# A change to a kernel

A Trainium2 kernel in Tile. Each change is traced through the code before it is run; then its result is given, and at the end why.

## The inputs

From the reference program:

~~~python
D_MODEL = 1024
BATCH = 1
SEQ = 256
DEPTH = 1
HEAD_DIM = 64
FOX_HEADS = 8
NSA_HEADS = 8
NSA_KV_GROUPS = 2
NSA_HPG = NSA_HEADS // NSA_KV_GROUPS
FOX_WIDTH = FOX_HEADS * HEAD_DIM
NSA_WIDTH = NSA_HEADS * HEAD_DIM
NSA_KV_WIDTH = NSA_KV_GROUPS * HEAD_DIM
CMP_BLOCK = 32
CMP_STRIDE = 16
SEL_BLOCK = 64
SEL_TOPN = 16
WINDOW = 512
FOX_Q_BLOCK = 128
NSA_Q_BLOCK = 64
REL_BUCKETS = 32
REL_MAX_DIST = 128
N_EXPERTS = 32
TOP_K = 4
D_EXPERT = D_MODEL
SWIGLU_LIMIT = 7.0
SWIGLU_ALPHA = 1.702
MOE_BLOCK = 256
RMS_EPS = 1e-6
NEG = -1e30
BIG = 1e9
IN_SIZES = (FOX_WIDTH, FOX_WIDTH, FOX_WIDTH, FOX_HEADS, NSA_WIDTH,
            NSA_KV_WIDTH, NSA_KV_WIDTH, NSA_KV_WIDTH, NSA_KV_WIDTH, NSA_KV_WIDTH, NSA_KV_WIDTH,
            3 * NSA_HEADS, D_MODEL, D_MODEL)
IN_WIDTH = sum(IN_SIZES)
kernel_name = "hybrid_fox_nsa_moe_block"
_drawn_inputs = setup_inputs
def setup_inputs(seed: int = 0) -> dict:
    key = jax.random.key(seed)
    ks = jax.random.split(key, 32)
    f32 = jnp.float32
    L, D, E, F = DEPTH, D_MODEL, N_EXPERTS, D_EXPERT
    def nrm(k, shape, s):
        return jax.random.normal(k, shape, f32) * s
    return {
        "x": nrm(ks[0], (BATCH, SEQ, D), 1.0),
        "c": nrm(ks[1], (BATCH, D), 1.0),
        "w_ada": nrm(ks[2], (L, D, 6 * D), 0.5 * D ** -0.5),
        "b_ada": nrm(ks[3], (L, 6 * D), 0.02),
        "g_mix_pre": 1.0 + nrm(ks[4], (L, D), 0.05),
        "g_mix_post": 1.0 + nrm(ks[5], (L, D), 0.05),
        "w_in": nrm(ks[6], (L, D, IN_WIDTH), D ** -0.5),
        "b_forget": jax.random.uniform(ks[7], (L, FOX_HEADS), f32, 3.0, 6.0),
        "pe_k": nrm(ks[8], (L, CMP_BLOCK, HEAD_DIM), 0.5),
        "pe_v": nrm(ks[9], (L, CMP_BLOCK, HEAD_DIM), 0.5),
        "w_cmp_k": nrm(ks[10], (L, CMP_BLOCK * HEAD_DIM, HEAD_DIM), (CMP_BLOCK * HEAD_DIM) ** -0.5),
        "w_cmp_v": nrm(ks[11], (L, CMP_BLOCK * HEAD_DIM, HEAD_DIM), (CMP_BLOCK * HEAD_DIM) ** -0.5),
        "w_fox_proj": nrm(ks[12], (L, FOX_WIDTH, D), FOX_WIDTH ** -0.5),
        "w_nsa_proj": nrm(ks[13], (L, NSA_WIDTH, D), NSA_WIDTH ** -0.5),
        "w_mix_out": nrm(ks[14], (L, D, D), D ** -0.5),
        "rel_bias": nrm(ks[15], (REL_BUCKETS, NSA_HEADS), 0.5),
        "g_ffn_pre": 1.0 + nrm(ks[16], (L, D), 0.05),
        "g_ffn_post": 1.0 + nrm(ks[17], (L, D), 0.05),
        "w_router": nrm(ks[18], (L, D, E), D ** -0.5),
        "b_router": nrm(ks[19], (L, E), 0.01),
        "w_gate": nrm(ks[20], (L, E, D, F), D ** -0.5),
        "b_gate": nrm(ks[21], (L, E, F), 0.01),
        "w_up": nrm(ks[22], (L, E, D, F), D ** -0.5),
        "b_up": nrm(ks[23], (L, E, F), 0.01),
        "w_down": nrm(ks[24], (L, E, F, D), F ** -0.5),
        "b_down": nrm(ks[25], (L, E, D), 0.01),
    }
def setup_inputs(seed=0):
    import zlib
    import numpy as np
    out = dict(_drawn_inputs(seed))
    spreads = {}
    factors = {'pe_k': 8.0,
     'g_ffn_post': 4.176,
     'b_router': 3.065,
     'b_gate': 8.0,
     'b_up': 8.0,
     'b_down': 8.0}
    for name, (base, spread) in spreads.items():
        noise = np.random.default_rng([zlib.crc32(name.encode()), seed]).standard_normal(out[name].shape)
        drawn = base * np.exp(spread * noise) if base else spread * noise
        out[name] = __import__('jax').numpy.asarray(drawn.astype(out[name].dtype))
    for name, factor in factors.items():
        out[name] = (out[name] * factor).astype(out[name].dtype)
    return out
~~~

## The kernel

This version passes the check below. Parts that the changes do not touch are left out, as marked.

~~~python
import math
from contextlib import ExitStack
import numpy as np
import concourse.bass as bass
import concourse.tile as tile
from concourse import mybir
from concourse._compat import with_exitstack
F32 = mybir.dt.float32
F32R = mybir.dt.float32r
BF = mybir.dt.bfloat16
I32 = mybir.dt.int32
U32 = mybir.dt.uint32
AF = mybir.ActivationFunctionType
OP = mybir.AluOpType
AX = mybir.AxisListType
ET = mybir.EngineType
S, D = 256, 1024
KT = D // 128
NE, TOPK = 32, 4
NBUCKET, MAXDIST = 32, 128
NEG = -1e30
EPS = 1e-6
LIMIT, ALPHA = 7.0, 1.702
CH = 64
C_ID, C_IOTA, C_SLOT, C_ES, C_QM, C_NP = 0, 128, 256, 259, 291, 297
C_U, C_CM, C_BD, C_RV, C_HS, C_FL, C_NF = 0, 128, 384, 392, 394, 402, 530
P_C, P_BADA, P_GPRE, P_GPOST, P_GFPRE, P_GFPOST, P_PEK, P_PEV, P_BF, P_BR, P_N = (
# ... lines 28 to 58 left out
def block_kernel(ctx: ExitStack, tc: tile.TileContext, consts_d, buck_d, params_d, relb_d, x_d, xT_d, wada_d, win_d,
                 wc_d, wfox_d, wnsa_d, wmix_d, wr_d, bias_d, wg_d, wu_d, wd_d, out_d):
    nc = tc.nc
    PS = bass.MemoryType.PSUM
    pers = ctx.enter_context(tc.tile_pool(name="pers", bufs=1, side="left"))
    pz = ctx.enter_context(tc.tile_pool(name="two", bufs=1, side="left"))
    A_BUFS, B_BUFS, C_BUFS, SPLITS = 7, 5, 3, 3
    poolA = ctx.enter_context(tc.tile_pool(name="strA", bufs=A_BUFS, side="left"))
    ring = [(poolA, "wa")] * A_BUFS
    ring_pos = [0]
    def stream(src, cut=False):
        pool, tag = ring[ring_pos[0] % len(ring)]
        ring_pos[0] += 1
        t = pool.tile([128, 2048], F32, name=tag, tag=tag, **({"bufs": SPLITS} if tag == "sp" else {}))
        n, cols = src.shape[1], src.shape[2]
        v = t[:, :n * cols].rearrange("p (a b) -> p a b", a=n)
        if cut:
            nc.sync.dma_start(v[:, :n // 2, :], src[:, :n // 2, :])
            nc.sync.dma_start(v[:, n // 2:, :], src[:, n // 2:, :])
        else:
            nc.sync.dma_start(v, src)
        return v
    frA = ctx.enter_context(ExitStack())
    fa = frA.enter_context(tc.tile_pool(name="frA", bufs=1, side="right"))
    frC = ctx.enter_context(ExitStack())
    fc = frC.enter_context(tc.tile_pool(name="frC", bufs=1, side="right"))
    frB = ctx.enter_context(ExitStack())
    fb = frB.enter_context(tc.tile_pool(name="frB", bufs=1, side="right"))
    frP = ctx.enter_context(ExitStack())
    pp = frP.enter_context(tc.tile_pool(name="psF", bufs=1, space=PS))
    par = pers.tile([128, P_N], F32, name="par")
    nc.sync.dma_start(par, params_d)
    cst = pers.tile([128, C_NP], F32, name="cst")
    nc.sync.dma_start(cst, consts_d[:, :C_NP])
    xt = pers.tile([128, 2, D], F32, name="xt")
    nc.sync.dma_start(xt, x_d.rearrange("(i p) d -> p i d", p=128))
    ident = cst[:, C_ID:C_ID + 128]
    iota1 = cst[:, C_IOTA:C_IOTA + 128]
    def load_ada(v, qs=range(4)):
        src = wada_d.rearrange("(n p) k -> p n k", p=128)
        for q in qs:
            ada_w[v, q] = stream(src[:, 8 * v + 2 * q:8 * v + 2 * q + 2, :])
    ada_w = {}
    buck = fb.tile([32, 768], F32, name="buck", tag="L3p", bufs=2)
    nc.sync.dma_start(buck, buck_d)
    relb = fb.tile([32, 8], F32, name="relb")
# ... lines 105 to 112 left out
    cstF = fa.tile([128, C_NF], F32, name="cstF")
    ucum = cstF[:, C_U:C_U + 128]
    def ps_pj(name="pj"):
        return pp.tile([128, 512], F32, name=name, tag="pj", bufs=2)
    def ps_s(name="sS"):
        return pp.tile([128, 2, 512], F32, name=name, tag="sS", bufs=2)
    def ps_t(name="pT"):
        return pp.tile([128, 512], F32, name=name, tag="pT", bufs=1)
    def ps_o(name="pO"):
        return pp.tile([128, 512], F32, name=name, tag="pO", bufs=1)
    small = pers
    def rsqrt(v, name):
        w = pers.tile([128, 4], F32, name=name)
        wi = w.bitcast(I32)
        nc.vector.tensor_scalar(w[:, 0:1], v[:, 0:1], 1.0 / D, EPS, op0=OP.mult, op1=OP.add)
        nc.vector.scalar_tensor_tensor(w[:, 0:1], v[:, 1:2], 1.0 / D, w[:, 0:1], op0=OP.mult, op1=OP.add)
        nc.vector.tensor_scalar(wi[:, 1:2], wi[:, 0:1], 1, None, op0=OP.arith_shift_right)
        nc.vector.tensor_scalar(wi[:, 2:3], wi[:, 1:2], -1.0, float(0x5f3759df), op0=OP.mult, op1=OP.add)
        nc.vector.tensor_scalar(w[:, 0:1], w[:, 0:1], -0.5, None, op0=OP.mult)
        y, t = w[:, 2:3], w[:, 3:4]
        for _ in range(3):
            nc.vector.tensor_scalar(t, w[:, 0:1], y, y, op0=OP.mult, op1=OP.mult)
            nc.vector.tensor_scalar(y, t, 1.5, y, op0=OP.add, op1=OP.mult)
        return y
    def square_sum(src, scr, ss):
        nc.scalar.activation(scr, src, AF.Square, accum_out=ss)
    ones = fa.tile([128, 128], F32, name="ones")
    nc.gpsimd.memset(ones, 1.0)
    scol = pers.tile([128, 8], F32, name="scol")
    nc.scalar.activation(scol, par[:, P_C:P_C + 8], AF.Sigmoid)
    nc.vector.tensor_tensor(scol, par[:, P_C:P_C + 8], scol, op=OP.mult)
    cb_ = pers.tile([128, D], F32, name="cbc")
    for b in range(2):
        ps = ps_pj("cbp")
# ... lines 147 to 149 left out
    xn = fc.tile([128, 4, D], F32, name="xn", tag="mg")
    xn = [xn[:, i, :] for i in range(2)]
    ss = pers.tile([128, 2, 2], F32, name="xss")
# ... lines 153 to 160 left out
    rrev = fb.tile([8, 384], F32, name="rrev", tag="p0", bufs=2)
# ... lines 162 to 164 left out
    adaT = pers.tile([128, 48], F32, name="adaT")
    def ada(v, qs=range(4)):
        for q in qs:
            for r in range(2):
                n = 8 * v + 2 * q + r
                w = ada_w[v, q][:, r, :]
                nc.vector.tensor_tensor_reduce(out=w, in0=w, in1=cb_, scale=1.0,
                                               scalar=par[:, P_BADA + n:P_BADA + n + 1], op0=OP.mult, op1=OP.add,
                                               accum_out=adaT[:, n:n + 1])
    SH1, SC1, GA1, SH2, SC2, GA2 = (adaT[:, 8 * i:8 * i + 8] for i in range(6))
    a1 = pers.tile([128, KT], F32, name="a1")
    def win_src(c0, cols, h):
        return win_d.rearrange("(k p) c -> p k c", p=128)[:, 4 * h:4 * h + 4, c0:c0 + cols]
    BLK = [("fk", 1312, 512), ("fq", 1824, 512),
           ("fv", 2336, 512), ("mf0", 2848, 512), ("mf1", 3360, 512), ("mn0", 3872, 512), ("mn1", 4384, 512)]
    blk_w = {}
    def load_blk(i):
        nm, c0, cols = BLK[i]
        blk_w[nm] = [stream(win_src(c0, cols, h)) for h in range(2)]
# ... lines 184 to 187 left out
    biasf = pers.tile([96, D], F32, name="biasf")
    nc.sync.dma_start(biasf, bias_d)
    wr = fa.tile([128, KT, 32], F32, name="wr")
    nc.sync.dma_start(wr, wr_d.rearrange("p (k e) -> p k e", k=KT))
    hhi = pz.tile([128, KT, S], F32R, name="hhi", tag="hzh")
    hlo = pz.tile([128, KT, S], F32R, name="hlo", tag="hzl")
    def split(w, n, cols):
        t = pz.tile([128, 2, 1024], F32R, name="wsp", tag="sp", bufs=SPLITS)
        hi, lo = t[:, 0, :], t[:, 1, :]
        hv = hi[:, :n * cols].rearrange("p (a b) -> p a b", a=n)
        lv = lo[:, :n * cols].rearrange("p (a b) -> p a b", a=n)
        nc.scalar.copy(hv, w)
        nc.vector.tensor_tensor(lv, w, hv.bitcast(F32), op=OP.subtract)
        return hv, lv
    def mm_T(ps, q, hv, lv):
        for k2 in range(2):
            kt = 2 * q + k2
            for ct in range(4):
                o = ps[ct // 2][:, (ct % 2) * 256:(ct % 2 + 1) * 256]
                c = slice(ct * 128, (ct + 1) * 128)
                nc.tensor.matmul(o, hv[:, k2, c], hhi[:, kt, :], start=(kt == 0 and ct % 2 == 0), stop=False,
                                 skip_group_check=True)
                nc.tensor.matmul(o, hv[:, k2, c], hlo[:, kt, :], start=False, stop=False, skip_group_check=True)
                nc.tensor.matmul(o, lv[:, k2, c], hhi[:, kt, :], start=False, stop=(kt == KT - 1),
                                 skip_group_check=True)
    def mm_N(ps, q, hv, lv):
        cols = hv.shape[2]
        for k2 in range(2):
            kt = 2 * q + k2
            for i in range(2):
                t = slice(i * 128, (i + 1) * 128)
                nc.tensor.matmul(ps[i][:, :cols], hhi[:, kt, t], hv[:, k2, :], start=(kt == 0), stop=False)
                nc.tensor.matmul(ps[i][:, :cols], hlo[:, kt, t], hv[:, k2, :], start=False, stop=False)
                nc.tensor.matmul(ps[i][:, :cols], hhi[:, kt, t], lv[:, k2, :], start=False, stop=(kt == KT - 1))
    def pairs(ps):
        return [ps[b].rearrange("p (a t) -> p a t", a=2) for b in range(2)]
    def proj_T(ws, evac):
        ps = [ps_pj("pjT") for _ in range(2)]
        for q in range(4):
            mm_T(ps, q, *split(ws[q // 2][:, 2 * (q % 2):2 * (q % 2) + 2, :], 2, 512))
        for b, v in enumerate(pairs(ps)):
            evac(b, v)
    def proj_N(ws, evac):
        ps = [ps_pj("pjN") for _ in range(2)]
        for q in range(4):
            mm_N(ps, q, *split(ws[q // 2][:, 2 * (q % 2):2 * (q % 2) + 2, :], 2, 512))
        for i in range(2):
            evac(i, ps[i])
    ps_small = [ps_pj("pjN") for _ in range(2)]
    ps_cmp, ps_nq = [[t[:, b, :] for b in range(2)] for t in (ps_s("pjC"), ps_s("pjQ"))]
    for q in range(4):
# ... lines 239 to 248 left out
        for k2 in range(2):
            kt = 2 * q + k2
            src = pt[:, k2 * 256:(k2 + 1) * 256]
            f = fb.tile([128, S], F32, name="hf", tag="p1", bufs=2)
# ... lines 253 to 258 left out
    BT = fb.tile([128, 8, 256], F32, name="BT")
# ... lines 260 to 264 left out
    vs = fb.tile([128, 2, 128], F32, name="vs")
    vw = fb.tile([128, 2, 128], F32, name="vw")
    zf = fb.tile([128, 2, 8], F32, name="zf")
    zg = fb.tile([128, 2, 24], F32, name="zg")
    def ev_small(i, ps):
        nc.vector.tensor_copy(vs[:, i, :], ps[:, 0:128])
        nc.scalar.copy(vw[:, i, :], ps[:, 128:256])
        nc.vector.tensor_tensor(zf[:, i, :], ps[:, 256:264], par[:, P_BF:P_BF + 8], op=OP.add)
        nc.vector.tensor_copy(zg[:, i, :], ps[:, 264:288])
    for i in range(2):
        ev_small(i, ps_small[i])
    lf = fb.tile([128, 2, 8], F32, name="lf")
    nc.scalar.activation(lf, zf, AF.Abs)
    nc.scalar.activation(lf, lf, AF.Exp, scale=-1.0)
    gts = fb.tile([128, 2, 24], F32, name="gts")
# ... lines 280 to 283 left out
    lf4 = fb.tile([128, 2, 4, 32], F32, name="lf4")
# ... lines 285 to 292 left out
    cumf = fb.tile([128, S], F32, name="cumf", tag="p1", bufs=2)
    XC = fb.tile([128, S], BF, name="XC")
    xt2 = fb.tile([128, S], BF, name="xt2", tag="p1", bufs=2)
# ... lines 296 to 300 left out
    hs = pers.tile([128, 8], BF, name="hs")
    nc.vector.tensor_copy(hs, cstF[:, C_HS:C_HS + 8])
    hsn = pers.tile([128, 8], BF, name="hsn")
    nc.vector.tensor_scalar(hsn, cstF[:, C_HS:C_HS + 8], -1.0, None, op0=OP.mult)
    xpk = fb.tile([128, 16, 2, 16], F32, name="xpk", tag="p0", bufs=2)
    xpv = fb.tile([128, 16, 2, 16], F32, name="xpv", tag="p0", bufs=2)
    nc.gpsimd.memset(xpk, 0.0)
    nc.gpsimd.memset(xpv, 0.0)
    ks = fb.tile([128, S], F32, name="ks")
    kw = fb.tile([128, S], F32, name="kw")
# ... lines 311 to 326 left out
    kcb = fb.tile([128, 2, 16], F32, name="kcb")
# ... lines 328 to 334 left out
    vbd = fb.tile([128, 8, 64], F32, name="vbd")
# ... lines 336 to 343 left out
    qn = fb.tile([128, 4, S], F32, name="qn")
    def ev_scale(dst):
        def f(b, ps):
            nc.scalar.mul(dst[:, 2 * b:2 * b + 2, :], ps, 0.125)
        return f
    def ev_copy(dst):
        def f(b, ps):
            nc.vector.tensor_copy(dst[:, 2 * b:2 * b + 2, :], ps)
        return f
    for b, v in enumerate(pairs(ps_nq)):
        ev_scale(qn)(b, v)
    qf = fb.tile([128, 4, S], F32, name="qf")
    kf = fb.tile([128, 4, S], F32, name="kf")
    vf = fb.tile([128, 2, 512], F32, name="vf")
    load_blk(0)
    proj_T(blk_w["fk"], ev_copy(kf))
    cb = fb.tile([128, 2, 4, 2, 16], F32, name="cb")
# ... lines 361 to 369 left out
    lc = fb.tile([128, 16, 16], F32, name="lc")
    nc.vector.tensor_tensor(lc, psc[:, :256].rearrange("p (a c) -> p a c", c=16),
                            cb.rearrange("p i j g c -> p (i j g) c"), op=OP.add)
    mc = fb.tile([128, 16], F32, name="mc")
# ... lines 374 to 387 left out
    pcT = fb.tile([128, S], F32, name="pcT_s")
    nc.scalar.copy(pcT, ppc[:, :S])
    y_hi, y_lo = {}, {}
    for br in ("n", "f"):
        y_hi[br] = fc.tile([128, 4, S], F32R, name="yhi" + br)
        y_lo[br] = fc.tile([128, 4, S], F32R, name="ylo" + br)
    def scores(q, k, sps, extra=None):
        for i, o, n in ((1, 0, 256), (0, 256, 128)):
            for g in range(2):
                h = slice(64 * g, 64 * g + 64)
                nc.tensor.matmul(sps[:, g, o:o + n], q[h, i * 128:(i + 1) * 128], k[h, 0:n], start=(i == 1),
                                 stop=(extra is None), skip_group_check=True)
        if extra is not None:
            extra(sps)
    def softmax(sps, bias, gate):
        L = fb.tile([128, 2, 384], F32, name="L", tag="L3p", bufs=2)
        m = fb.tile([128, 2, 2], F32, name="m", tag="m", bufs=3)
        s = fb.tile([128, 2, 2], F32, name="s", tag="s", bufs=3)
# ... lines 406 to 419 left out
    def attend(L, v, ops, first, last):
# ... lines 421 to 424 left out
        p0 = fb.tile([128, 2, 256], F32, name="p0", tag="p0", bufs=2)
# ... lines 426 to 429 left out
        p1 = fb.tile([128, 2, 128], F32, name="p1", tag="p1", bufs=2)
# ... lines 431 to 437 left out
    def y_out(br, j, ops):
        nc.scalar.copy(y_hi[br][:, j, :], ops[:, :S])
        nc.vector.tensor_tensor(y_lo[br][:, j, :], ops[:, :S], y_hi[br].bitcast(F32)[:, j, :], op=OP.subtract)
    def nsa_pair(j):
        ops = ps_o("nO")
        nc.tensor.matmul(ops[:, :S], vbd[:, 2 * j:2 * j + 2, :].rearrange("p g d -> p (g d)"), pcT, start=True, stop=False,
                         skip_group_check=True)
        for b, (k, v) in enumerate(((ks, vs), (kw, vw))):
            sps = ps_s("nS")
            scores(qn[:, j, :], k, sps)
            L = softmax(sps, lambda g: BT[:, 4 * g + j, :], gj[:, :, j, :, 1 + b])
            attend(L, lambda g, kt: v[:, kt, 64 * g:64 * g + 64], ops, False, b == 1)
        y_out("n", j, ops)
    cm = cstF[:, C_CM:C_CM + 256]
    def fox_pair(j):
        def decay(sps):
            for g in range(2):
                h = 2 * j + g
                for i, o, n in ((1, 0, 256), (0, 256, 128)):
                    nc.tensor.matmul(sps[:, g, o:o + n], hsn[:, h:h + 1].to_broadcast([128, 128]), XC[:, 0:n],
                                     start=False, stop=False, skip_group_check=True)
                    nc.tensor.matmul(sps[:, g, o:o + n], XC[:, i * 128:(i + 1) * 128],
                                     hs[:, h:h + 1].to_broadcast([128, n]), start=False, stop=True,
                                     skip_group_check=True)
# ... lines 462 to 464 left out
        L = softmax(sps, lambda g: cm, None)
        attend(L, lambda g, kt: vf[:, kt, (2 * j + g) * 64:(2 * j + g + 1) * 64], ops, True, True)
        y_out("f", j, ops)
    mg = fc.tile([128, 16, S], F32, name="mg", tag="mg")
    def ev_mg(c):
        def f(b, ps):
            (nc.scalar.copy if b else nc.vector.tensor_copy)(mg[:, 4 * c + 2 * b:4 * c + 2 * b + 2, :], ps)
        return f
# ... lines 473 to 486 left out
    def ev_fv(i, ps):
        (nc.scalar.copy if i else nc.vector.tensor_copy)(vf[:, i, :], ps)
# ... lines 489 to 496 left out
    poolB = ctx.enter_context(tc.tile_pool(name="strB", bufs=B_BUFS, side="left", reuse_waits="tile"))
    ring_pos[0] = 0
    ring[:] = [(poolA, "wa")] * 6 + [(poolB, "wb")] * 2
    def rows_src(w, k0, n):
        return w.rearrange("(k p) c -> p k c", p=128)[:, k0:k0 + n, :]
# ... lines 502 to 506 left out
    zhi = pz.tile([128, KT, S], F32R, name="zhi", tag="hzh")
    zlo = pz.tile([128, KT, S], F32R, name="zlo", tag="hzl")
    gp1 = pers.tile([128, KT], F32, name="gp1")
    nc.vector.tensor_tensor(gp1, GA1, par[:, P_GPOST:P_GPOST + 8], op=OP.mult)
    a2 = pers.tile([128, KT], F32, name="a2")
    nc.vector.tensor_scalar(a2, SC2, 1.0, None, op0=OP.add)
    nc.vector.tensor_tensor(a2, a2, par[:, P_GFPRE:P_GFPRE + 8], op=OP.mult)
    G1 = fa.tile([128, D], F32, name="G1")
# ... lines 515 to 548 left out
    wr2 = fa.tile([128, KT, 32], F32, name="wr2")
# ... lines 550 to 556 left out
    rcs = pers.tile([128, 1], F32, name="rcs")
# ... lines 558 to 560 left out
    rcb = pers.tile([128, 32], F32, name="rcb")
    nc.vector.tensor_tensor(rcb, prc[:, 0:32], par[:, P_BR:P_BR + 32], op=OP.add)
    def route(src, h, i, buf, acc):
        pt = ps_pj("nT")
        for g in range(4):
            nc.tensor.transpose(pt[:, g * 128:(g + 1) * 128], src[:, g * 128:(g + 1) * 128], ident)
        nc.scalar.copy(buf, pt)
        for g in range(4):
            nc.tensor.matmul(acc[32 * g:32 * g + 32, i * 128:(i + 1) * 128], wr2[:, 4 * h + g, :],
                             buf[:, g * 128:(g + 1) * 128], start=(h == 0 and i == 0), stop=(h == 1),
                             skip_group_check=True, tile_position=(0, 32 * g))
    def gather_groups(acc, pool, name):
        rpart = pool.tile([128, S], F32, name=name)
        nc.scalar.copy(rpart, acc[:, :S])
        pl = ps_o(name)
        for i in range(2):
            nc.tensor.matmul(pl[:, i * 32:i * 32 + 32], rpart[:, i * 128:(i + 1) * 128], cst[:, C_ES:C_ES + 32],
                             start=True, stop=True)
        return pl
    frD = ctx.enter_context(ExitStack())
    fd = frD.enter_context(tc.tile_pool(name="frD", bufs=1, side="right", reuse_waits="tile"))
# ... lines 582 to 586 left out
    xlg = pers.tile([128, 2, 32], F32, name="xlg")
# ... lines 588 to 590 left out
    poolC = ctx.enter_context(tc.tile_pool(name="strC", bufs=C_BUFS, side="left", reuse_waits="tile"))
    frE = ctx.enter_context(ExitStack())
    fe = frE.enter_context(tc.tile_pool(name="frE", bufs=1, side="right", reuse_waits="tile"))
    mx = [ps_s("mix") for _ in range(2)]
    mgs = [fe.tile([128, 2, 512], F32, name=f"mgs{h}") for h in range(2)]
    ss = pers.tile([128, 2, 2], F32, name="mss")
    prm = ps_t("rM")
    for h in range(2):
# ... lines 599 to 616 left out
        for i in range(2):
            route(mgs[h][:, i, :], h, i, fe.tile([128, 512], F32, name="mTc", tag="mTc", bufs=2), prm)
    r1 = [rsqrt(ss[:, i], f"mrs{i}") for i in range(2)]
    prl = gather_groups(prm, fe, "rMp")
    ss2 = pers.tile([128, 2, 2], F32, name="yss")
# ... lines 622 to 630 left out
    lg = pers.tile([128, 2, 32], F32, name="lg")
    for i in range(2):
        nc.vector.scalar_tensor_tensor(lg[:, i, :], xlg[:, i, :], r2[i], rcb, op0=OP.mult, op1=OP.add)
    v8 = pers.tile([128, 2, 8], F32, name="v8")
    i8 = pers.tile([128, 2, 8], U32, name="i8")
# ... lines 636 to 638 left out
    f8 = pers.tile([128, 2, 8], F32, name="f8")
    nc.vector.tensor_scalar(f8, i8, 1.0, None, op0=OP.add)
    oh = fa.tile([128, 2, 32, 4], F32, name="oh")
    M = pers.tile([128, 2, 32], F32, name="M")
    Mb = pers.tile([128, 2, 32], BF, name="Mb")
# ... lines 644 to 648 left out
    ub = fa.tile([128, 2, 128], BF, name="ub")
# ... lines 650 to 657 left out
    pos = pers.tile([128, 2, 32], F32, name="pos")
    nc.vector.tensor_tensor(pos, pq[:, :64].rearrange("p (i e) -> p i e", i=2), M, op=OP.mult)
    cnt = pers.tile([1, 32], I32, name="cnt")
    nc.vector.tensor_copy(cnt, pq[0:1, 64:96])
    cmaxf = pers.tile([1, 1], F32, name="cmaxf")
    nc.vector.tensor_reduce(cmaxf, pq[0:1, 64:96], axis=AX.X, op=OP.max)
    cmax = pers.tile([1, 1], I32, name="cmax")
# ... lines 665 to 671 left out
    mo = ctx.enter_context(tc.tile_pool(name="moe", bufs=1, side="right", reuse_waits="tile"))
    pm = ctx.enter_context(tc.tile_pool(name="psM", bufs=1, space=PS))
    res = {}
    def new_yacc():
        res["y"] = pz.tile([128, 2, D], F32, name="yacc", tag="hzh")
        nc.gpsimd.memset(res["y"], 0.0)
    def ps_w(name="pw"):
        return pm.tile([128, 512], F32, name=name, tag="pw", bufs=4)
    def ps_x(name="px"):
        return pm.tile([128, 512], F32, name=name, tag="px", bufs=2)
    def ps_c(name="pcc"):
        return pm.tile([128, 512], F32, name=name, tag="pcc", bufs=2)
    def gather(ohs, xg):
        for b in range(2):
            ps = ps_x("gx")
            for k in range(4):
                kt = 4 * b + k
                for i in range(2):
                    pe = nc.tensor.matmul(ps[:, k * 128:(k + 1) * 128], xt[:, i, kt * 128:(kt + 1) * 128], ohs[:, i],
                                          start=(i == 0), stop=(i == 1))
            for k in range(4):
                kt = 4 * b + k
                src = ps[:, k * 128:(k + 1) * 128]
                if k % 2:
                    act_ = nc.scalar.activation(xg[:, kt, :], src, AF.Identity, bias=SH2[:, kt:kt + 1],
                                                scale=a2[:, kt:kt + 1])
                else:
                    dve = nc.vector.tensor_scalar(xg[:, kt, :], src, a2[:, kt:kt + 1], SH2[:, kt:kt + 1], op0=OP.mult,
                                                  op1=OP.add)
        return pe, act_, dve
    def glu(gps, act):
        n = act.shape[1]
        nc.vector.tensor_scalar(act, gps, LIMIT, None, op0=OP.min)
        sgm = mo.tile([128, 512], F32, name="sgm", tag="sgm")[:, :n]
        nc.scalar.activation(sgm, act, AF.Sigmoid, scale=ALPHA)
        nc.vector.tensor_tensor(act, act, sgm, op=OP.mult)
    def lift(ups, act):
        nc.vector.tensor_scalar(ups, ups, -LIMIT, LIMIT, op0=OP.max, op1=OP.min)
        nc.vector.scalar_tensor_tensor(act, ups, 1.0, act, op0=OP.add, op1=OP.mult)
    def weigh(dps, wsl, hi, lo):
        nc.scalar.activation(hi, dps, AF.Copy, scale=wsl)
        nc.vector.scalar_tensor_tensor(lo, dps, wsl, hi.bitcast(F32), op0=OP.mult, op1=OP.subtract)
    def combine(ys, st):
        for i in range(2):
            for h in range(2):
                cps = ps_c("cc")
                for n in range(2):
                    nc.tensor.matmul(cps, st[:, i * 128:(i + 1) * 128], ys[n][:, h * 512:(h + 1) * 512], start=(n == 0),
                                     stop=(n == 1))
                dst = res["y"][:, i, h * 512:(h + 1) * 512]
                nc.vector.tensor_tensor(dst, cps, dst, op=OP.add)
    def slot_rows(e, st, shift, col):
        pb_ = ps_x("pb")
        nc.tensor.matmul(pb_[:, :S], esel[:, e:e + 1].to_broadcast([32, 128]), posT, start=True, stop=True)
        nc.vector.tensor_scalar(st, pb_[:, :S], -float(shift), cst[:, C_SLOT + col:C_SLOT + col + 1], op0=OP.add,
                                op1=OP.is_equal)
    def onehot(e, c, reps):
        oh1 = mo.tile([128, 2, 128], F32, name="oh1", tag="oh1")
        w = 128 // reps
        for i in range(2):
            src = pos[:, i, e:e + 1]
            if c:
                pc_ = mo.tile([128, 1], F32, name="posc", tag="posc", bufs=2)
                nc.vector.tensor_scalar(pc_, src, -128.0 * c, None, op0=OP.add)
                src = pc_
            nc.vector.tensor_scalar(oh1[:, i, :].rearrange("p (a s) -> p a s", a=reps),
                                    iota1[:, None, :w].to_broadcast([128, reps, w]), src, r2[i], op0=OP.is_equal,
                                    op1=OP.mult)
        return oh1
    def slot_weights(e, c, reps):
        oh1 = onehot(e, c, reps)
        wsl = mo.tile([128, 4], F32, name="wsl", tag="wsl", bufs=2)
        pw_ = ps_x("pwsl")
        for i in range(2):
            nc.tensor.matmul(pw_[:, 0:1], oh1[:, i], W[:, i, e:e + 1], start=(i == 0), stop=(i == 1))
        if reps == 1:
            nc.vector.tensor_copy(wsl[:, 0:1], pw_[:, 0:1])
        else:
            q = C_QM if reps == 4 else C_QM + 4
            nc.vector.tensor_scalar(wsl[:, 0:reps], cst[:, q:q + reps], pw_[:, 0:1], None, op0=OP.mult)
        return wsl
    def turn(act, aT):
        n = act.shape[1]
        pt = ps_x("aTp")
        for b in range(n // 128):
            nc.tensor.transpose(pt[:, b * 128:(b + 1) * 128], act[:, b * 128:(b + 1) * 128], ident)
        nc.scalar.copy(aT[:, 0:n], pt[:, 0:n])
    def products(ps, e, m, lhs, w, reps):
        M, N = 128 // reps, min(512, D // reps)
        for r in range(reps):
            k = slice(32 * m, 32 * m + 32)
            nc.tensor.matmul(ps[r * M:(r + 1) * M, :N], cst[k, C_ES + e:C_ES + e + 1].to_broadcast([32, M]),
                             biasf[k, r * N:(r + 1) * N], start=True, stop=False, skip_group_check=True,
                             tile_position=(32 * m, r * M))
        for kt in range(KT):
            for r in range(reps):
                nc.tensor.matmul(ps[r * M:(r + 1) * M, :N], lhs(kt), w[kt // 2][:, kt % 2, r * N:(r + 1) * N],
                                 start=False, stop=(kt == KT - 1), skip_group_check=True, tile_position=(0, r * M))
    def products_128(e, m, lhs, w):
        ps = [ps_w("full") for _ in range(2)]
        k = slice(32 * m, 32 * m + 32)
        for h in range(2):
            nc.tensor.matmul(ps[h], cst[k, C_ES + e:C_ES + e + 1].to_broadcast([32, 128]),
                             biasf[k, h * 512:(h + 1) * 512], start=True, stop=False)
        for kt in range(KT):
            rows = w(kt) if callable(w) else w[kt // 2][:, kt % 2, :]
            for h in range(2):
                nc.tensor.matmul(ps[h], lhs(kt), rows[:, h * 512:(h + 1) * 512], start=False, stop=(kt == KT - 1))
        return ps
    engs = [ET.PE, ET.Activation, ET.DVE]
    xg, rv, act, ysst = {}, {}, {}, {}
    def load_w(w, e):
        if (w.name, e) in ahead:
            return ahead.pop((w.name, e))
        return [stream(rows_src(w[e], 2 * a, 2), cut=w is wd_d and e == NE - 1 and a == 3) for a in range(4)]
    first = [stream(rows_src(wg_d[0], 2 * a, 2)) for a in (2, 3)]
    ahead = {}
    for w, e in ((wu_d, 0), (wg_d, 1), (wu_d, 1), (wd_d, 0)):
        ahead[w.name, e] = load_w(w, e)
    two = []
    for a, tag in enumerate(("hzh", "hzl")):
        t = pz.tile([128, 2, D], F32, name="w" + tag, tag=tag)
        nc.sync.dma_start(t, rows_src(wg_d[0], 2 * a, 2))
        two.append(t)
    ahead[wg_d.name, 0] = two + first
    def by_count(e, few, many):
        with tc.If(rv[e] > CH, preferred_fallthrough_block=False) as cmp:
            many()
        with cmp.Else():
            with tc.If(rv[e] > 32, preferred_fallthrough_block=False) as cmp2:
                few(2)
            with cmp2.Else():
                few(4)
    def gather_pair(e):
        o2 = mo.tile([128, 2, 2, CH], F32, name="oh2", tag="oh2")
        for i in range(2):
            for d in range(2):
                nc.vector.tensor_scalar(o2[:, i, d], iota1[:, :CH], pos[:, i, e + d:e + d + 1], r2[i], op0=OP.is_equal,
                                        op1=OP.mult)
        x2 = mo.tile([128, KT, 2, CH], F32, name="xg2", tag="xg", bufs=2)
        last = gather(o2.rearrange("p i d s -> p i (d s)"), x2.rearrange("p k e s -> p k (e s)"))
        with ExitStack() as order:
            for ins in last:
                order.enter_context(tc.issue_after(ins.ins))
            for d in range(2):
                xg[e + d] = x2[:, :, d, :]
                rv[e + d] = nc.values_load(cnt[0:1, e + d:e + d + 1], engines=engs)
    def big(name):
        return mo.tile([128, D], F32, name=name, tag="big")
    def gate_full(w, e, c, x1, a):
        gather(onehot(e, c, 1), x1)
        ps = products_128(e, 0, lambda kt: x1[:, kt, :], w)
        for h in range(2):
            glu(ps[h], a[:, h * 512:(h + 1) * 512])
    def up_full(w, e, x1, a):
        ps = products_128(e, 1, lambda kt: x1[:, kt, :], w)
        for h in range(2):
            lift(ps[h], a[:, h * 512:(h + 1) * 512])
    def turn_full(a, aT):
        for h in range(2):
            turn(a[:, h * 512:(h + 1) * 512], aT[:, h * 512:(h + 1) * 512])
    def down_full(w, e, c, aT, ys, st):
        dps = products_128(e, 2, lambda kt: aT[:, kt * 128:(kt + 1) * 128], w)
        wsl = slot_weights(e, c, 1)
        slot_rows(e, st, 128 * c, 2)
        for h in range(2):
            weigh(dps[h], wsl[:, 0:1], ys[0][:, h * 512:(h + 1) * 512], ys[1][:, h * 512:(h + 1) * 512])
    def new_act():
        return mo.tile([128, D], F32, name="act", tag="act", bufs=2)
    def new_ys():
        t = pz.tile([128, 2, D], F32R, name="ys", tag="hzl")
        return [t[:, n, :] for n in range(2)], mo.tile([128, S], F32R, name="st", tag="st")
    def new_x1():
        return big("xg1").rearrange("p (k s) -> p k s", k=KT)
    def expert_gate(e):
        w = load_w(wg_d, e)
        act[e], x1 = new_act(), new_x1()
        xg[e] = xg[e], x1
        def few(reps):
            n = D // reps
            ps = ps_w("gate")
            products(ps, e, 0, lambda kt: xg[e][0][:, kt, 0:128 // reps], w, reps)
            glu(ps[:, :n], act[e][:, 0:n])
        by_count(e, few, lambda: gate_full(w, e, 0, x1, act[e]))
    def expert_up(e, before):
        w = load_w(wu_d, e)
        def few(reps):
            before()
            n = D // reps
            ps = ps_w("up")
            products(ps, e, 1, lambda kt: xg[e][0][:, kt, 0:128 // reps], w, reps)
            lift(ps[:, :n], act[e][:, 0:n])
        def many():
            before()
            up_full(w, e, xg[e][1], act[e])
        by_count(e, few, many)
    def expert_down(e, w):
        ys, st = ysst[e] = new_ys()
        aT = big("aT")
        def few(reps):
            n = D // reps
            turn(act[e][:, 0:n], aT[:, 0:n])
            av = aT[:, 0:n].rearrange("p (b r s) -> p b r s", b=n // 128, r=reps)
            dps = ps_w("dn")
            products(dps, e, 2, lambda kt: av[:, kt % (n // 128), kt // (n // 128), :], w, reps)
            wsl = slot_weights(e, 0, reps)
            slot_rows(e, st, 0, 0 if reps == 4 else 1)
            s = mo.tile([128, 512], F32, name="s", tag="sgm")[:, :n]
            nc.scalar.copy(s, dps[:, :n])
            for r in range(reps):
                c = slice(r * n, (r + 1) * n)
                weigh(s, wsl[:, r:r + 1], ys[0][:, c], ys[1][:, c])
        def many():
            turn_full(act[e], aT)
            down_full(w, e, 0, aT, ys, st)
        by_count(e, few, many)
    def overflow():
        def rows_of(w, e):
            def f(kt):
                t = mo.tile([128, D], F32, name="wrow", tag="xg", bufs=2)
                nc.sync.dma_start(t, w[e][kt * 128:(kt + 1) * 128, :])
                return t
            return f
        with tc.If(nc.values_load(cmax, min_val=0, max_val=S) > 128, preferred_fallthrough_block=False):
            for e in range(NE):
                r_e = nc.values_load(cnt[0:1, e:e + 1], min_val=0, max_val=S)
                with tc.If(r_e > 128, preferred_fallthrough_block=False):
                    x1, a, aT = new_x1(), pz.tile([128, 2, D], F32, name="acto", tag="hzl")[:, 0, :], big("aT")
                    gate_full(rows_of(wg_d, e), e, 1, x1, a)
                    up_full(rows_of(wu_d, e), e, x1, a)
                    turn_full(a, aT)
                    ys, st = new_ys()
                    down_full(rows_of(wd_d, e), e, 1, aT, ys, st)
                    combine(ys, st)
    gather_pair(0)
    e4 = pers.tile([128, 2, 4], F32, name="e4")
    s4 = pers.tile([128, 2, 4], F32, name="s4")
# ... lines 909 to 913 left out
    den = pers.tile([128, 2], F32, name="den")
    nc.vector.tensor_reduce(den, e4, axis=AX.X, op=OP.add)
    nc.vector.reciprocal(den, den)
    nc.vector.tensor_tensor(e4, e4, den[:, :, None].to_broadcast([128, 2, 4]), op=OP.mult)
    W = pers.tile([128, 2, 32], F32, name="W")
    oh = mo.tile([128, 2, 32, 4], F32, name="ohW", tag="oh1")
    for i in range(2):
        nc.vector.tensor_tensor(oh[:, i], cst[:, C_IOTA:C_IOTA + 32][:, :, None].to_broadcast([128, 32, 4]),
                                f8[:, i, None, 0:4].to_broadcast([128, 32, 4]), op=OP.is_equal)
        nc.vector.tensor_tensor(oh[:, i], oh[:, i], e4[:, i, None, :].to_broadcast([128, 32, 4]), op=OP.mult)
    nc.vector.tensor_reduce(W, oh, axis=AX.X, op=OP.add)
    r2i = pers.tile([128, 2], F32, name="r2i")
    for i in range(2):
# ... lines 927 to 931 left out
    esel = pers.tile([32, 32], BF, name="esel")
    nc.vector.tensor_copy(esel, cst[:32, C_ES:C_ES + 32])
    posT = pers.tile([32, S], BF, name="posT")
    nc.vector.tensor_copy(posT, pqt[:32, :S])
    gp2 = pers.tile([128, KT], F32, name="gp2")
    for e in range(NE + 1):
        if NE - 10 < e < NE - 1 and e % 2 == 0:
            q = (e - NE + 8) // 2
            load_ada(5, (q,))
            ada(5, (q,))
        if e == NE - 1:
            nc.vector.tensor_tensor(gp2, GA2, par[:, P_GFPOST:P_GFPOST + 8], op=OP.mult)
        if e == NE:
            G2 = mo.tile([128, D], F32, name="G2", tag="act", bufs=2)
            for b in range(2):
                pt = ps_x("gT2")
                for k in range(4):
                    nc.tensor.transpose(pt[:, k * 128:(k + 1) * 128],
                                        gp2[:, 4 * b + k:4 * b + k + 1].to_broadcast([128, 128]), ident)
                nc.scalar.copy(G2[:, b * 512:(b + 1) * 512], pt)
        if e < NE:
            expert_gate(e)
            if e == 0:
                new_yacc()
            if e % 2 == 1 and e + 1 < NE:
                gather_pair(e + 1)
            expert_up(e, (lambda: combine(*ysst[e - 2])) if e > 1 else (lambda: None))
        if e:
            w = load_w(wd_d, e - 1)
            if e == NE - 1:
                overflow()
            if e == NE:
                combine(*ysst[NE - 2])
            expert_down(e - 1, w)
    combine(*ysst[NE - 1])
    ss = pers.tile([128, 2, 2], F32, name="oss")
    yacc = res["y"]
    yg = pz.tile([128, 2, D], F32, name="yg", tag="hzl")
    yg = [yg[:, i, :] for i in range(2)]
    for i in range(2):
        sq = mo.tile([128, D], F32, name="osq", tag="xg", bufs=2)
        for h in range(2):
            c = slice(h * 512, (h + 1) * 512)
            square_sum(yacc[:, i, c], sq[:, c], ss[:, i, h:h + 1])
            nc.gpsimd.tensor_tensor(yg[i][:, c], yacc[:, i, c], G2[:, c], op=OP.mult)
    r = [rsqrt(ss[:, i], f"ors{i}") for i in range(2)]
    for i in range(2):
        for h in range(2):
            c = slice(h * 512, (h + 1) * 512)
            nc.vector.scalar_tensor_tensor(yacc[:, i, c], yg[i][:, c], r[i], xt[:, i, c], op0=OP.mult, op1=OP.add)
            nc.sync.dma_start(out_d[i * 128:(i + 1) * 128, c], yacc[:, i, c])
def kernel(**inputs):
    import concourse.bacc as _bacc
    from concourse.bass_utils import run_bass_kernel_spmd as _run
    a = {k: np.asarray(v) for k, v in inputs.items()}
    f = lambda n: np.ascontiguousarray(a[n][0])
    col = lambda v: np.ascontiguousarray(v.reshape(-1, 128).T)
    rep = lambda v: np.broadcast_to(v.reshape(1, -1), (128, v.size))
    def pe(v):
        w = v.reshape(16, 2, 64).transpose(2, 1, 0).reshape(64, 32)
        return np.concatenate([w, w], 0)
    c, b = shape_constants()
    params = np.concatenate([col(a["c"][0]), col(a["b_ada"][0]), col(a["g_mix_pre"][0]), col(a["g_mix_post"][0]),
                             col(a["g_ffn_pre"][0]), col(a["g_ffn_post"][0]), pe(a["pe_k"][0]), pe(a["pe_v"][0]),
                             rep(a["b_forget"][0]), rep(a["b_router"][0])], 1)
    w = a["w_in"][0]
    o = dict(fq=0, fk=512, fv=1024, ff=1536, nq=1544, kcm=2056, vcm=2184, ksl=2312, vsl=2440, kwn=2568, vwn=2696,
             ng=2824, mf=2848, mn=3872)
    cut = lambda n, k: w[:, o[n]:o[n] + k]
    nq = cut("nq", 512).reshape(D, 2, 4, 64).transpose(0, 2, 1, 3).reshape(D, 512)
    w_in = np.concatenate([cut("vsl", 128), cut("vwn", 128), cut("ff", 8), cut("ng", 24),
                           cut("kcm", 128), cut("vcm", 128), cut("ksl", 128), cut("kwn", 128), nq,
                           cut("fk", 512), cut("fq", 512), cut("fv", 512), cut("mf", 1024), cut("mn", 1024)], 1)
    cmpw = lambda n: a[n][0].reshape(16, 128, 64).transpose(1, 0, 2).reshape(128, 1024)
    w_ada = a["w_ada"][0].T
    arrays = {
        "consts": c, "bucket_consts": b, "params": params, "rel_bias": a["rel_bias"],
        "x": a["x"][0], "xT": a["x"][0].T, "w_ada": w_ada, "w_in": w_in, "w_cmp": np.concatenate([cmpw("w_cmp_k"), cmpw("w_cmp_v")], 1),
        "w_fox_proj": a["w_fox_proj"][0],
        "w_nsa_proj": a["w_nsa_proj"][0].reshape(2, 4, 64, D).transpose(1, 0, 2, 3).reshape(512, D),
        "w_mix_out": a["w_mix_out"][0],
        "w_router": a["w_router"][0].reshape(KT, 128, NE).transpose(1, 0, 2).reshape(128, KT * NE),
        "biases": np.concatenate([a["b_gate"][0], a["b_up"][0], a["b_down"][0]], 0),
        "w_gate": a["w_gate"][0], "w_up": a["w_up"][0], "w_down": a["w_down"][0],
    }
    nc = _bacc.Bacc("TRN2", target_bir_lowering=False, num_devices=1)
    feed, args = {}, []
    for n, v in arrays.items():
        v = np.ascontiguousarray(v)
        feed[f"in_{n}_dram"] = v
        args.append(nc.dram_tensor(f"in_{n}_dram", v.shape, mybir.dt.from_np(v.dtype), kind="ExternalInput").ap())
    args.append(nc.dram_tensor("out_0_dram", (S, D), F32, kind="ExternalOutput").ap())
    with tile.TileContext(nc) as tc:
        block_kernel(tc, *args)
    r = _run(nc, [feed], core_ids=[0])
    return r.results[0]["out_0_dram"].reshape(1, S, D)
~~~

## The check

Each version is built for the chip and then run in the instruction-level simulator with its race detector on. The run must end, and the outputs must be finite and agree with the reference within bounds. A version can fail by a data race, a semaphore race, a deadlock, NaN or inf, wrong values, a read of memory that it has not written, or a refusal by the build. The simulator fills memory that was never written with NaN and refuses most reads of bytes that still belong to an earlier tile. Tile gives a tile its slot at its first write; tiles of one tag take their slots in the order in which the code first writes them, while other ready work may be reordered; a deadlock over slots is found when the kernel is built. The race detector takes semaphore waits and drains, with what follows from them, as order. Queue order serves between TensorE's matmuls and transposes, except in the row-tile case below; on another engine it does not order a compute instruction's write after an earlier compute instruction's read, whatever the distance. It also counts as data races, when nothing orders them, two engines on one PSUM bank and 32-partition quadrant, reads included; two matmuls from different row tiles of one tiling mode into one bank and quadrant; and two Pool instructions in which different Q7 cores both read or both write the same 16 partitions, the cores being counted from each operand's start partition. A wait on an engine's compute instruction covers its earlier compute instructions. Most reads of SBUF or PSUM bytes last written under another tensor's name are refused, padding included.

## Change 1, to the kernel above

~~~diff
--- before.py
+++ after.py
@@ -711,13 +711,15 @@
     def weigh(dps, wsl, hi, lo):
         nc.scalar.activation(hi, dps, AF.Copy, scale=wsl)
         nc.vector.scalar_tensor_tensor(lo, dps, wsl, hi.bitcast(F32), op0=OP.mult, op1=OP.subtract)
+    def add_slots(ps, ys, st, i, h, start, stop):
+        for n in range(2):
+            nc.tensor.matmul(ps, st[:, i * 128:(i + 1) * 128], ys[n][:, h * 512:(h + 1) * 512],
+                             start=(start and n == 0), stop=(stop and n == 1))
     def combine(ys, st):
         for i in range(2):
             for h in range(2):
                 cps = ps_c("cc")
-                for n in range(2):
-                    nc.tensor.matmul(cps, st[:, i * 128:(i + 1) * 128], ys[n][:, h * 512:(h + 1) * 512], start=(n == 0),
-                                     stop=(n == 1))
+                add_slots(cps, ys, st, i, h, True, True)
                 dst = res["y"][:, i, h * 512:(h + 1) * 512]
                 nc.vector.tensor_tensor(dst, cps, dst, op=OP.add)
     def slot_rows(e, st, shift, col):
@@ -961,25 +963,27 @@
             if e == NE - 1:
                 overflow()
             if e == NE:
-                combine(*ysst[NE - 2])
+                total = {(i, h): (ps_w if h else ps_c)("tot") for i in range(2) for h in range(2)}
+                for (i, h), ps in total.items():
+                    nc.tensor.matmul(ps, ident, res["y"][:, i, h * 512:(h + 1) * 512], start=True, stop=False)
+                    add_slots(ps, *ysst[NE - 2], i, h, False, False)
             expert_down(e - 1, w)
-    combine(*ysst[NE - 1])
+    for (i, h), ps in total.items():
+        add_slots(ps, *ysst[NE - 1], i, h, False, True)
     ss = pers.tile([128, 2, 2], F32, name="oss")
-    yacc = res["y"]
-    yg = pz.tile([128, 2, D], F32, name="yg", tag="hzl")
-    yg = [yg[:, i, :] for i in range(2)]
+    yg = [mo.tile([128, D], F32, name="yg0", tag="big"), mo.tile([128, D], F32, name="yg1", tag="act", bufs=2)]
     for i in range(2):
         sq = mo.tile([128, D], F32, name="osq", tag="xg", bufs=2)
         for h in range(2):
             c = slice(h * 512, (h + 1) * 512)
-            square_sum(yacc[:, i, c], sq[:, c], ss[:, i, h:h + 1])
-            nc.gpsimd.tensor_tensor(yg[i][:, c], yacc[:, i, c], G2[:, c], op=OP.mult)
+            square_sum(total[i, h], sq[:, c], ss[:, i, h:h + 1])
+            nc.vector.tensor_tensor(yg[i][:, c], total[i, h], G2[:, c], op=OP.mult)
     r = [rsqrt(ss[:, i], f"ors{i}") for i in range(2)]
     for i in range(2):
         for h in range(2):
             c = slice(h * 512, (h + 1) * 512)
-            nc.vector.scalar_tensor_tensor(yacc[:, i, c], yg[i][:, c], r[i], xt[:, i, c], op0=OP.mult, op1=OP.add)
-            nc.sync.dma_start(out_d[i * 128:(i + 1) * 128, c], yacc[:, i, c])
+            nc.vector.scalar_tensor_tensor(xt[:, i, c], yg[i][:, c], r[i], xt[:, i, c], op0=OP.mult, op1=OP.add)
+            nc.sync.dma_start(out_d[i * 128:(i + 1) * 128, c], xt[:, i, c])
 def kernel(**inputs):
     import concourse.bacc as _bacc
     from concourse.bass_utils import run_bass_kernel_spmd as _run
~~~

### Trace

1. Hunks in order.
 - `add_slots` is new: two matmuls per call, `st` by `ys[0]` and `ys[1]`, into a bank given by the caller, with start and stop flags.
 - `combine` calls it with `True, True`.
 - At `e == NE`, `combine` on expert 30 gives way to four tiles `total[i, h]`: tag "pcc" for h=0, tag "pw" for h=1. Each gets an identity product of `res["y"]`, then expert 30's slots.
 - After the loop expert 31's slots are added.
 - The tail reads `total` from PSUM. `yg` moves from "hzl" to tags "big" and "act". The product with G2 moves from GpSimd to VectorE. The result is written into `xt`, and the output DMAs read `xt`.

2. `combine`: with `True, True`, n=0 gives start=True, stop=False and n=1 gives start=False, stop=True. These are the removed flags and operands. The calls `add_slots(ps, *ysst[NE - 2], i, h, False, False)` unpack `(ys, st)`, so the arguments land on ps, ys, st, i, h, start, stop.

3. PSUM capacity. Tags: pw 4, px 2, pcc 2, each tile [128,512] F32, one 2 KiB bank: 8 banks. `total` takes pcc for (0,0) and (1,0), and pw for (0,1) and (1,1). Is another pcc wanted while those live? `ps_c` is called only in `combine`. Its callers are `expert_up` (last at e=31, on expert 29) and `overflow` (e=31, before the e=32 body). Nothing after `total` asks for pcc.

4. Does expert_down(31) find pw slots? Two of four stay held. The `many` branch asks for two ("full"), few(2) for one, few(4) for one: four requests in code order. If slots were held until the whole If ended, or handed out strictly in rotation, the third request would wait for `total`, which is released only after the loop: a cycle. Slots come from a free pool, so rotation is not the rule. Release inside branches is shown by tag "sgm", which has one buffer: in `expert_gate` the many branch writes it twice, and each few branch once more, so one slot must pass from branch to branch. Likewise px has two buffers and `many` in `expert_down` makes two "aTp", one "pwsl" and one "pb". With two free pw slots, `many` holds two at once, evacuated by `weigh`, and the few branches then hold one each. No cycle forms.

5. Accumulation. For each bank the first instruction is `matmul(ps, ident, res["y"][:, i, ...], start=True, stop=False)` over all 128 partitions and 512 columns. The Trainium skill's PSUM page says such a first matmul clears the bits of the bank and quadrants it writes and overwrites the data; later ones add. Per bank: 1 identity, 2 for expert 30, 2 for expert 31, with stop only on the last. Can expert_down(31) clear these bits in between? Its start matmuls go to "full", "dn", px tiles, all in other banks, since two live tiles never share one. The 32-row bias matmuls in `products` also land in "dn". The row-tile conflict needs a shared bank, which is absent.

6. Operand legality and values of the identity product. `ident` is `cst[:, 0:128]`, F32, DMA-written; yacc is F32, [128,512]. Both operands of that instruction are F32; the slot products are F32R on both sides. Only different instructions mix the kinds, each adding fp32 into PSUM. identᵀ·y = y. yacc is memset whole in `new_yacc`, then added to by VectorE, so no unwritten byte meets a zero weight. The overflow sums are in yacc before, since `overflow()` runs at e=31. Experts 0 to 29 are in yacc by then, 30 and 31 come through `add_slots`: 32 experts, each once.

7. Waits lost with the old `combine` at e=32. It ordered reads of `ysst[30]` before `new_ys` of expert 31 reused "hzl" and "st" (one buffer each). The new `add_slots` on `ysst[30]` is likewise written before `expert_down(31)`, and its PE reads precede the release. The `ysst[31]` reads come after that expert's writes. No reader of "hzl" is left beyond it, as `yg` no longer uses the tag.

8. yg slots. "big", one buffer: expert 31's `aT` is its last tile, read by `products` or `products_128` inside the If; `yg0` follows. "act", two buffers: act[30], act[31], G2, yg1. G2 takes act[30]'s slot, freed after expert_down(30) at e=31. yg1 takes act[31]'s, freed after expert_down(31). G2 stays live to the last product, in the other slot. Could yg1 wait for G2, whose last read comes after yg1's first write? Only if act[31] were never released; its last reads are in expert_down(31), earlier. Sizes are [128,1024] F32 in both tags, so SBUF does not grow.

9. Tail reads of PSUM. `square_sum(total[i, h], ...)`: ScalarE reads PSUM, writes `sq` and `ss` in SBUF. `nc.vector.tensor_tensor(yg[i][:, c], total[i, h], G2[:, c])`: one PSUM input, one SBUF input, legal for VectorE; the PSUM page allows at most one tensor input there. The two engines read the same bank with no data dependency. Is that a collision? Dependencies are tracked per bank, and a same-bank pair of two engines within a tensor is serialised, reads included. `gather` has the same pattern: odd k on ScalarE, even k on VectorE, one `ps`. PE may still be finishing (1,1) while (0,0) is read; these are separate banks. GpSimd no longer touches the path, which matters since it could not read PSUM.

10. Indices: `total[i, h]` holds columns h·512 to h·512+511 of token block i, matching `c`. First trip (0,0): yg0[:, 0:512]; last (1,1): yg1[:, 512:1024]. `ss[:, i, h]` is filled four times, then `rsqrt` reads both columns.

11. Writing into `xt`. `scalar_tensor_tensor(xt[:, i, c], yg, r[i], xt[:, i, c])` reads and writes the same elements at the same positions, within a single instruction. Other readers of xt in the printed lines are the `gather` matmuls, the last one in `overflow`, long before; the tile's access history orders the write after them. Each output DMA reads the quarter just written, and later writes go to other quarters. The residual value is read before being replaced, each quarter once. Both SBUF inputs start at partition 0.

12. Weighing. Left-out lines do not touch this tail's logic. The riskiest new access is the pair of pw banks held across expert 31's If. It closes because slots come from a free pool, and the one-buffer `sgm` tile shows release between branches. Next is ScalarE and VectorE sharing a `total` bank, closed by bank-level dependencies. No fault was found; the forecast is that the version passes.

Verdict before the run: it passes the check (chance of passing: 87 in 100).

### Result

The version deadlocked.

~~~text
DeadlockException: Deadlock detected!
Tile full_24260 (needed by I-24247, BassTileConditionalBlock from kernel.py::800) is waiting for a slot of tag 'pw' of pool 'psM' (bufs=4); only 2 of that tag's slots are held (by tot_24229, tot_24231), but this control-flow block can't start until as many are free as its body uses.
If the tiles on a line above must be live at the same time, raise bufs= for their tag or give some of them another tag.
  line 1028, in kernel: with tile.TileContext(nc) as tc:
~~~

## Trying a fix

The message says that a `full` tile needs a `pw` slot inside a conditional block, while `tot_24229` and `tot_24231` hold two of the four. They are `total[0, 1]` and `total[1, 1]`, made by `ps_w if h else ps_c`. The last `add_slots` that fills them stands after `expert_down(31)`, so neither is free before that block. Its body asks for `pw` four times: two `full` in `many`, one `dn` in each `few`. As the message puts it, this block can't start until as many `pw` slots are free as its body uses, and two are too few. Step 4 counted live tiles instead. A repair must hold no `pw` or `px` bank across the block. Only the two `pcc` banks qualify, so the h=1 totals must start after it, with expert 30's h=1 slots first added to `res["y"]` before `hzl` is reused.

~~~diff
--- before.py
+++ after.py
@@ -716,7 +716,7 @@
             nc.tensor.matmul(ps, st[:, i * 128:(i + 1) * 128], ys[n][:, h * 512:(h + 1) * 512],
                              start=(start and n == 0), stop=(stop and n == 1))
-    def combine(ys, st):
+    def combine(ys, st, hs=range(2)):
         for i in range(2):
-            for h in range(2):
+            for h in hs:
                 cps = ps_c("cc")
                 add_slots(cps, ys, st, i, h, True, True)
@@ -964,9 +964,13 @@
                 overflow()
             if e == NE:
-                total = {(i, h): (ps_w if h else ps_c)("tot") for i in range(2) for h in range(2)}
+                combine(*ysst[NE - 2], (1,))
+                total = {(i, 0): ps_c("tot") for i in range(2)}
                 for (i, h), ps in total.items():
                     nc.tensor.matmul(ps, ident, res["y"][:, i, h * 512:(h + 1) * 512], start=True, stop=False)
                     add_slots(ps, *ysst[NE - 2], i, h, False, False)
             expert_down(e - 1, w)
+    for i in range(2):
+        total[i, 1] = ps_w("tot")
+        nc.tensor.matmul(total[i, 1], ident, res["y"][:, i, 512:1024], start=True, stop=False)
     for (i, h), ps in total.items():
         add_slots(ps, *ysst[NE - 1], i, h, False, True)
~~~

Across expert 31's block only the two `pcc` banks stay held, and its body asks for none; all four `pw` and both `px` slots can come free. The two `cc` tiles are released by their VectorE adds before `tot` needs them. Each h=1 column still gets every expert once, expert 30 through `res["y"]`. PSUM stays at eight banks. The remaining risk is a fault in the new tail, such as the `big` and `act` slots or the PSUM reads, which the deadlock hid. Chance of passing: 88 in 100.

The patched version passed the check.

The run confirms that the deadlock is gone once no `pw` slot is held across expert 31's block; the patched version was not run on a chip. The patch cures the fault. It gives up starting the h=1 totals before that block, and expert 30's h=1 slots go through `res["y"]` again. "A repair must hold no `pw` or `px` bank" is too strong: tiles shared by the branches would lower the block's own demand instead.

## Why change 1 failed

The message gives the deciding rule: the block "can't start until as many are free as its body uses". That the body counts for four is likely; the refusal shows that it wants more than two, although only one branch runs and none needs more than two. Before change 1, `cps` used "pcc", so no "pw" tile stayed live across the block.

On a chip. The build stops while the instructions are being ordered, so no program exists and nothing reaches a chip.

The trace in hindsight. Step 4 went wrong. It counted "four requests in code order" correctly and named the cycle, then dismissed it: "With two free pw slots, `many` holds two at once" and "No cycle forms". It assumed that a block may start with what its widest branch needs at once and pass slots on inside.

Its evidence, the single "sgm" buffer, shows only that one slot can serve several branch tiles once the block has the whole tag. It says nothing of starting with half of the tag held outside; "sgm" has no outside holder at that point. Tile's handling of an If as one unit that outside instructions cannot enter pointed the other way, though the counting rule itself is stated only by the message.

Step 12 repeated the error by calling the pw banks closed. Step 3 holds: nothing after `total` asks for pcc, and the patched version rests on that.

To carry over. When a change keeps tiles live across a Tile If, count the tiles of that tag first written in the branches of the block, all branches together, up to the tag's number of buffers, and compare that count with the slots left free at its start; the need of the widest branch is not enough to go by. The cap matters: this block writes more than two "px" tiles with two buffers, and it builds because no "px" slot is held across it. Tiles made once before the If and shared by the branches lower that count, though they hold slots themselves; starting the long-lived tiles after the block frees the slots.
